# A change to a kernel

A Trainium2 kernel in Tile for eight cores. Each change is traced through the code before it is run; then its result is given, and at the end why.

## The inputs

From the reference program:

~~~python
D_MODEL = 1024
BATCH = 1
SEQ = 128
DEPTH = 2
DEC_BATCH = 1
DEC_SEQ = 1024
PAST_LEN = 256
GRID_W = 64
N_EVEN = (DEPTH + 1) // 2
N_ODD = DEPTH // 2
A_WIDTH = D_MODEL // 2
HEAD_DIM = 64
N_HEADS_A = A_WIDTH // HEAD_DIM
WIN_H_MAX = 8
WIN_W = 16
B_WIDTH = D_MODEL - A_WIDTH
POOL_WINDOWS = (2, 4, 8, 16)
N_POOL = len(POOL_WINDOWS)
POOL_GROUP = B_WIDTH // N_POOL
C_WIDTH = D_MODEL
CONV_K = 31
D_FF = 2816
FFN_CONV_K = 3
N_MOD = 6
Q_BLOCK = 128
EPS = 1e-6
NEG_INF = -1e30
kernel_name = "hybrid_natten_pool_conformer_dit_step"
_drawn_inputs = setup_float32
def setup_float32(seed: int = 0) -> dict:
    key = jax.random.key(0)
    ks = jax.random.split(key, 32)
    f32 = jnp.float32
    def nrm(k, shape, s):
        return jax.random.normal(k, shape, f32) * s
    def gain(k, shape):
        return 1.0 + 0.02 * jax.random.normal(k, shape, f32)
    D = D_MODEL
    return {
        "x_prompt": nrm(ks[0], (BATCH, SEQ, D), 1.0),
        "x_sample": nrm(ks[1], (DEC_BATCH, DEC_SEQ, D), 1.0),
        "cache_k": nrm(ks[2], (DEC_BATCH, N_EVEN, PAST_LEN, N_HEADS_A, HEAD_DIM), 1.0),
        "cache_v": nrm(ks[3], (DEC_BATCH, N_EVEN, PAST_LEN, N_HEADS_A, HEAD_DIM), 1.0),
        "c": nrm(ks[4], (DEC_BATCH, D), 1.0),
        "c_ctx": nrm(ks[5], (D,), 1.0),
        "norm_mix": gain(ks[6], (DEPTH, D)),
        "norm_ffn": gain(ks[7], (DEPTH, D)),
        "w_mod": nrm(ks[8], (DEPTH, D, N_MOD * D), 0.5 * D ** -0.5),
        "b_mod": nrm(ks[9], (DEPTH, N_MOD * D), 0.02),
        "w_in_ab": nrm(ks[10], (N_EVEN, D, 3 * A_WIDTH + B_WIDTH), D ** -0.5),
        "q_gain": gain(ks[11], (N_EVEN, HEAD_DIM)),
        "k_gain": gain(ks[12], (N_EVEN, HEAD_DIM)),
        "rpb": nrm(ks[13], (N_EVEN, N_HEADS_A, 2 * WIN_H_MAX - 1, 2 * WIN_W - 1), 0.1),
        "pool_w": nrm(ks[14], (N_EVEN, N_POOL, POOL_GROUP, POOL_GROUP), POOL_GROUP ** -0.5),
        "pool_scale": gain(ks[15], (N_EVEN, B_WIDTH)),
        "w_out_ab": nrm(ks[16], (N_EVEN, A_WIDTH + B_WIDTH, D), (A_WIDTH + B_WIDTH) ** -0.5),
        "conv_pw1": nrm(ks[17], (N_ODD, D, 2 * C_WIDTH), D ** -0.5),
        "conv_dw": nrm(ks[18], (N_ODD, CONV_K, C_WIDTH), CONV_K ** -0.5),
        "conv_dw_b": nrm(ks[19], (N_ODD, C_WIDTH), 0.02),
        "conv_ln_g": gain(ks[20], (N_ODD, C_WIDTH)),
        "conv_ln_b": nrm(ks[21], (N_ODD, C_WIDTH), 0.02),
        "conv_pw2": nrm(ks[22], (N_ODD, C_WIDTH, D), C_WIDTH ** -0.5),
        "ffn_w_in": nrm(ks[23], (DEPTH, D, 2 * D_FF), D ** -0.5),
        "ffn_conv_w": nrm(ks[24], (DEPTH, FFN_CONV_K, 2 * D_FF), FFN_CONV_K ** -0.5),
        "ffn_conv_b": nrm(ks[25], (DEPTH, 2 * D_FF), 0.02),
        "ffn_w_out": nrm(ks[26], (DEPTH, D_FF, D), D_FF ** -0.5),
    }
def setup_float32(seed=0):
    import zlib
    import numpy as np
    out = dict(_drawn_inputs(seed))
    spreads = {}
    factors = {'cache_k': 16.342,
     'cache_v': 14.204,
     'norm_mix': 2.806,
     'norm_ffn': 6.423,
     'q_gain': 8.0,
     'k_gain': 9.862,
     'rpb': 64.0,
     'pool_scale': 8.0,
     'conv_dw_b': 24.15,
     'conv_ln_g': 200.0,
     'conv_ln_b': 191.179,
     'ffn_conv_b': 7.008}
    for name, (base, spread) in spreads.items():
        noise = np.random.default_rng([zlib.crc32(name.encode()), seed]).standard_normal(out[name].shape)
        drawn = base * np.exp(spread * noise) if base else spread * noise
        out[name] = __import__('jax').numpy.asarray(drawn.astype(out[name].dtype))
    for name, factor in factors.items():
        out[name] = (out[name] * factor).astype(out[name].dtype)
    return out
def setup_inputs():
    return {k: jnp.asarray(v).astype(jnp.bfloat16) for k, v in setup_float32(0).items()}
~~~

## The kernel

This version passes the check below. Parts that the changes do not touch are left out, as marked.

~~~python
import contextlib
import ml_dtypes
import numpy as np
from concourse import bass, mybir
from concourse.expressions import smax, smin
BF = mybir.dt.bfloat16
F32 = mybir.dt.float32
A = mybir.AluOpType
AF = mybir.ActivationFunctionType
ET = mybir.EngineType
G = [list(range(8))]
EPS = 1e-6
NEG = -1e30
W = 148
WI = 146
SEGS = ((0, 0, 130), (1, 130, 148))
EDGES = (0, 129, 130, 147)
ALL = ("core_a", "core_b", "hbm")
LNEXP = "natural_log_exp_and_others"
ARS = "abs_reciprocal_sqrt_and_small"
SILU = "silu_and_others"
def input_shard_spec():
    return {
        "cache_k": (None, None, None, ALL, None),
        "cache_v": (None, None, None, ALL, None),
        "rpb": (None, ALL, None, None),
        "c": (None, ALL),
        "c_ctx": (ALL,),
        "w_mod": (None, ALL, None),
    }
def band_tables():
    tab = np.zeros((4, 128, 6, 128), np.float32)
    def window(n, w):
        m = np.zeros((n, n), np.float64)
        for t in range(n):
            lo = min(max(t - w // 2, 0), n - 1)
            hi = min(max(t - w // 2 + w - 1, 0), n - 1)
            m[lo : hi + 1, t] = 1.0 / (hi - lo + 1)
            m[t, t] -= 1.0
        return m
    for g, w in enumerate((2, 4, 8, 16)):
        full = window(512, w)
        tab[g, :, 0] = full[0:128, 128:256]
        tab[g, :, 1] = full[128:256, 128:256]
        tab[g, :, 2] = full[256:384, 128:256]
        tab[g, :, 3] = full[0:128, 0:128]
        tab[g, :, 4] = full[384:512, 384:512]
        tab[g, :, 5] = window(128, w)
    return tab.astype(ml_dtypes.bfloat16)
def select_tables():
    sel = np.zeros((8, 128, 2, W), np.float32)
    for p in range(8):
        s = min(max(128 * p - 1, 0), 894)
        for j in range(130):
            c = s + j - 128 * p + 1
            if 0 <= c <= 129:
                sel[p, j % 128, j // 128, c] = 1.0
        t = min(max(16 * p - 1, 0), 110)
        for j in range(18):
            c = t + j - 16 * p + 1
            if 0 <= c <= 17:
                sel[p, 2 + j, 1, 130 + c] = 1.0
    return sel.astype(ml_dtypes.bfloat16)
def const_blob():
    col = np.arange(64)
    cs = np.clip(col - 8, 0, 48)
    ok = (col[None, :] >= cs[:, None]) & (col[None, :] < cs[:, None] + 16)
    vneg = np.where(ok, 0.0, NEG)
    flip = np.zeros((128, 128))
    flip[0:64] = np.tile(np.eye(64)[::-1], (1, 2))
    parts = [
        np.eye(128),
        np.kron(np.eye(2), np.ones((64, 64))),
        np.concatenate([vneg, vneg], 0),
        flip,
        np.tile(np.eye(32), (4, 1)),
    ]
    return np.concatenate(parts, 1).astype(ml_dtypes.bfloat16)
def kernel(tc, ins, outs):
    nc = tc.nc
    edge_np = np.ones((8, 4), np.float32)
    edge_np[0, 0] = edge_np[0, 2] = 0.0
    edge_np[7, 1] = edge_np[7, 3] = 0.0
    em_np = np.zeros((8, W), np.float32)
    for i, c in enumerate(EDGES):
        em_np[:, c] = (1.0 - edge_np[:, i]) * 1e19
    c_blob = nc.inline_tensor(const_blob(), name="c_blob")
    c_edge = nc.inline_tensor(edge_np, name="c_edge")
    c_em = nc.inline_tensor(em_np.astype(ml_dtypes.bfloat16), name="c_em")
    c_band = nc.inline_tensor(np.ascontiguousarray(np.repeat(band_tables(), 2, 0)), name="c_band")
    c_sel = nc.inline_tensor(select_tables(), name="c_sel")
    rpbs = nc.dram_tensor("rpb_pad", [15, 128], BF)
    def dep(inst, name, sync=True):
        cls = mybir.DependencyClass.Sync if sync else mybir.DependencyClass.NoSync
        tc.add_manual_dep(inst, name, mybir.DependencyInfo(cls, mybir.DependencyReason.DATA), reason="order")
    with contextlib.ExitStack() as es:
        P1 = es.enter_context(tc.sbuf_pool(name="persist", bufs=1))
        RING = es.enter_context(tc.sbuf_pool(name="ring", bufs=21))
        early = es.enter_context(contextlib.ExitStack())
        WK = early.enter_context(tc.sbuf_pool(name="work", bufs=3))
        psum = {}
        def psum_phase(name, **bufs):
            if "es" in psum:
                psum["es"].close()
            psum["es"] = contextlib.ExitStack()
            pool = psum["es"].enter_context(tc.psum_pool(name=name, bufs=8, reuse_waits="tile"))
            psum["pool"] = pool
            psum["bufs"] = bufs
        def mm(shape, dt=F32, tag="mm"):
            return psum["pool"].tile(shape, dt, tag=tag, name=tag, bufs=psum["bufs"][tag])
        def P(shape, dt, name, tag=None):
            return P1.tile(shape, dt, name=name, tag=tag or name)
        es.enter_context(tc.manual_schedule(engines={ET.PE}))
        ordered = es.enter_context(contextlib.ExitStack())
        ordered.enter_context(tc.manual_schedule(engines={ET.Activation, ET.DVE}))
        psum_phase("psA", mm=8)
        wq = []
        gates = []
        smalls = []
        def wload(srcs):
            t = RING.tile([128, 8, 256], BF, tag="w", name="w")
            for dst, src in srcs(t):
# ... lines 123 to 127 left out
                gates.clear()
                wq.append(last.ins.name)
            for _ in range(min(2, len(smalls))):
                smalls.pop(0)()
            return t
        def kchunk(src2d, c0, k0=0, nk=8):
            def f(t):
                cols = slice(c0, c0 + 256) if isinstance(c0, int) else bass.ds(c0, 256)
                v = src2d[k0 * 128 : (k0 + nk) * 128, cols].rearrange("(k p) n -> p k n", p=128)
                yield t[:, 0:4, :], v[:, 0:4, :]
                yield t[:, 4:nk, :], v[:, 4:nk, :]
            return wload(f)
        def mchunk(l, c0, parts=2):
            def f(t):
                v, n = t[:].rearrange("p k n -> p (k n)"), 2048 // parts
                for i in range(parts):
                    yield v[:, i * n : i * n + n], ins["w_mod"][l, :, c0 + i * n : c0 + i * n + n]
            return wload(f)
        rows = {}
        def rowset(name, n):
            t = P([n, 128], BF, "row_" + name)
            state = [0]
            def add(eng, key, ap2d):
                m = ap2d.shape[0]
                eng.dma_start(out=t[state[0] : state[0] + m, :], in_=ap2d)
                rows[key] = (name, state[0])
                state[0] += m
            return t, add
        def kp(ap):
            return ap.rearrange("l (k p) -> (l k) p", p=128)
# ... lines 158 to 172 left out
        def table(name, *after):
            i = nc.scalar.preload_act_table_set(name)
            for a in after:
                dep(i.ins, a.ins.name, sync=False)
            return i
# ... lines 178 to 209 left out
        for l in range(2):
            fct.append((P([128, 128], BF, f"fcr0_{l}"), P([48, 128], BF, f"fcr1_{l}")))
        def load(out, in_):
            smalls.append(lambda: nc.sync.dma_start(out=out, in_=in_))
        def row(add, key, ap):
            smalls.append(lambda: add(nc.sync, key, ap))
        nc.sync.dma_start(out=rpbs[:], in_=rp[:])
        for nm in ("q_gain", "k_gain"):
# ... lines 218 to 235 left out
        def warm(n, cols=512):
            p = mm([128, 512], tag="mm" if "mm" in psum["bufs"] else "op")
            for _ in range(n):
                nc.tensor.matmul(p[:, 0:cols], ones128, ones[:, 0:cols], start=True, stop=True)
        warm(8)
        pars = {}
        def transpose_rows(name, t):
            n = t.shape[0]
            p = mm([128, n], BF, tag="mm" if "mm" in psum["bufs"] else "tp")
            nc.tensor.transpose(p[:], t[:], ident[0:n, 0:n])
            par = P([128, n], F32, "par_" + name)
            nc.vector.tensor_copy(par[:], p[:])
            pars[name] = par
        def pcol(key, i=0, n=1):
            name, r = rows[key]
            return pars[name][:, r + i : r + i + n]
# ... lines 252 to 263 left out
        def modmm(ps, i0, t, n=16):
            for m in range(n):
                nc.tensor.matmul(
                    ps[:, i0 + m, :],
                    t[:, m // 2, (m % 2) * 128 : (m % 2) * 128 + 128],
                    sc[:],
                    start=True,
                    stop=True,
                )
        def modsum(dst, every, bias, between=lambda: None):
            n = dst.shape[1]
            nc.vector.tensor_reduce(
                out=dst.rearrange("p j t -> p (j t)"),
                in_=every[:].rearrange("p r j t -> p (j t) r"),
                axis=mybir.AxisListType.X,
                op=A.add,
            )
            between()
            nc.vector.tensor_tensor(out=dst, in0=dst, in1=bias.unsqueeze(2).broadcast_to([128, n, 2]), op=A.add)
        def coll(dst, src, **kw):
            with tc.collective(replica_groups=G, shared_outs=[dst], sems=1) as cc:
                inc = cc.remote_dma_broadcast_einops(dst, src, remote_sem=cc.sems[0], **kw)
                cc.wait_inc(cc.sems[0], inc, acquire=[dst])
        def gather(dst, src, pat):
            coll(dst[:], src[:], repeat=pat)
        def a2a(dst, src):
            coll(dst[:], src[:], rearrange="R p S f -> S p R f")
        mod = [P([128, 48, 2], F32, "mod0"), P([128, 48, 2], F32, "mod1")]
        def winc(part):
            return [kchunk(ins["w_in_ab"][0], part * 512 + c * 256) for c in range(2)]
# ... lines 294 to 312 left out
        sqs = [WK.tile([128, 2, W], BF, tag="sq2", name="sq2", bufs=4) for _ in range(4)]
# ... lines 314 to 322 left out
        def rsq(dst, src, e=eps):
            return nc.scalar.activation(dst, src, AF.Abs_reciprocal_sqrt, bias=e[:])
# ... lines 325 to 328 left out
        def xnorm(k2, eng):
            eng.tensor_tensor(
                out=xr[:, 2 * k2 : 2 * k2 + 2, :],
                in0=x0[:, 2 * k2 : 2 * k2 + 2, :],
                in1=rs0[:].unsqueeze(1).broadcast_to([128, 2, W]),
                op=A.mult,
            )
# ... lines 336 to 339 left out
        for j0, n in ((0, 8), (8, 7)):
# ... lines 341 to 344 left out
            )
            pms.append((pm, j0, n))
        band = P([128, 6, 128], BF, "band")
        edge = P([128, 4], F32, "edge")
        emask = P([1, W], BF, "emask")
        modsum(mod[0][:, 0:16, :], every0, pcol("b_mod0", 0, 16), lambda: xnorm(1, nc.vector))
        xnorm(2, nc.vector)
        def mod_scale(l, chunk, gname, name):
            t = P([128, 8, 2], F32, name)
            g = pcol(gname, 8 * l, 8).unsqueeze(2).broadcast_to([128, 8, 2])
            nc.vector.scalar_tensor_tensor(
                out=t[:], in0=mod[l][:, 8 * chunk : 8 * chunk + 8, :], scalar=1.0, in1=g, op0=A.add, op1=A.mult
            )
            return t
# ... lines 359 to 362 left out
        def ctx_bc(t, k0):
            return t[:, k0 : k0 + 8, 1:2].broadcast_to([128, 8, 17])
# ... lines 365 to 398 left out
        kg = P([128, 1], F32, "kg")
        def proj(chunks, hs, mids=None):
            ps = [mm([128, 2, WI]) for _ in range(2)]
            n = len(hs) * 8
            for i in range(n):
                for f in (mids or {}).get(i, ()):
                    f()
                h, k = hs[i // 8], i % 8
                for p_, w in zip(ps, chunks):
                    for j in range(2):
                        nc.tensor.matmul(
# ... lines 410 to 417 left out
        def head_sq(ps):
            sq = WK.tile([128, 2, WI], BF, tag="qsq", name="qsq", bufs=4)
            nc.scalar.activation(sq[:], ps[:], AF.Square)
            return sq
        def head_scale(sq):
            s2 = mm([128, 2 * WI])
            nc.tensor.matmul(s2[:], blk, sq[:].rearrange("p j w -> p (j w)"), start=True, stop=True)
            rr = WK.tile([128, 2, WI], F32, tag="qr", name="qr", bufs=3)
            r = rr[:].rearrange("p j w -> p (j w)")
            head_scale.last = rsq(r, s2[:], eps64)
            return rr
        def slots(t, pair, e):
            return t[:, 4 * pair : 4 * pair + 4, :].rearrange("p (t e) w -> p t e w", e=2)[:, :, e, :]
        def k_out(pair, ps, rr):
            for e in range(2):
                o = 64 * e
                w = nc.vector.scalar_tensor_tensor(
                    out=slots(sndk, pair, e),
                    in0=ps[o : o + 64],
                    scalar=kg[o : o + 64],
                    in1=rr[o : o + 64],
                    op0=A.mult,
                    op1=A.mult,
                )
            return w
        qf = [WK.tile([128, 2, WI], F32, tag="qf", name="qf", bufs=2) for _ in range(2)]
        def q_scale(pair, ps, rr):
            nc.vector.scalar_tensor_tensor(out=qf[pair][:], in0=ps[:], scalar=qg[:], in1=rr[:], op0=A.mult, op1=A.mult)
        def q_hi(pair, copy):
            for e in range(2):
                o = 64 * e
                copy[e](slots(sndq, pair, e)[o : o + 64], qf[pair][o : o + 64])
        def q_lo(pair):
            for e in range(2):
                o, u = 64 * e, 64 - 64 * e
                w = nc.vector.tensor_tensor(
                    out=slots(sndq, pair, e)[u : u + 64],
                    in0=qf[pair][o : o + 64],
                    in1=slots(sndq, pair, e)[o : o + 64],
                    op=A.subtract,
                )
            return w
        def one(w, hs, mids=None):
            ps = mm([128, 2, WI])
            n = len(hs) * 8
# ... lines 463 to 481 left out
        kch = P([128, 2, 128], BF, "kch")
        nc.vector.tensor_scalar(out=qg[:], in0=pcol("q_gain"), scalar1=1.0, scalar2=None, op0=A.mult)
        nc.vector.tensor_scalar(out=kg[:], in0=pcol("k_gain"), scalar1=8.0, scalar2=None, op0=A.mult)
        def k_fin():
            krr = [head_scale(q) for q in ksq]
            for pair in range(2):
                k_out(pair, kps[pair], krr[pair])
        def q_fin(pair, ps, sq):
            q_scale(pair, ps, head_scale(sq))
            q_hi(pair, (nc.gpsimd.tensor_copy, nc.scalar.copy if pair else nc.gpsimd.tensor_copy))
            if pair:
                bias(1, 0)
                bias(1, 1)
            return q_lo(pair)
        def bias(i, e):
            pm, j0, n = pms[i]
            p = slice(64 * e, 64 * e + 64)
            nc.scalar.copy(mbig[p, j0 + e : j0 + e + n, :], pm[p, 0:n, :])
        q0 = one(winq[0], (h0, h0l), {5: [k_fin]})
        q0sq = head_sq(q0)
        bias(0, 0)
        cB = es.enter_context(contextlib.ExitStack())
        cc = cB.enter_context(
            tc.collective(
                replica_groups=G, shared_outs=[rcvq[:], rcvk[:], rcvv[:], everyb[:], kvall[:], rcv2[:]], sems=5
            )
        )
        inc = cc.remote_dma_broadcast_einops(
            rcvk[0:64], sndk[:], remote_sem=cc.sems[4], rearrange="R p S f -> S p R f"
        )
        cc.wait_inc(cc.sems[4], inc, acquire=[rcvk[0:64]])
        q1 = one(winq[1], (h0, h0l), {5: [lambda: q_fin(0, q0, q0sq)]})
        bias(0, 1)
        q1sq = head_sq(q1)
        snd_w = []
        vps = proj(winv, (h0,), {2: [lambda: snd_w.append(q_fin(1, q1, q1sq))]})
        inc = cc.remote_dma_broadcast_einops(rcvq[:], sndq[:], remote_sem=cc.sems[0], rearrange="R p S f -> S p R f")
        cc.wait_inc(cc.sems[0], inc, acquire=[rcvq[:]])
        for w in (
            nc.gpsimd.tensor_copy(mint[0:64, 0:8, :], mbig[0:64, 3:11, :]),
# ... lines 522 to 524 left out
        wmb = [mchunk(0, 2048)]
        wmb.append(mchunk(0, 4096))
        for pair, ps in enumerate(vps):
            for e in range(2):
                copy = nc.scalar.copy if e else nc.vector.tensor_copy
                copy(slots(sndv, pair, e)[64:128], ps[64 * e : 64 * e + 64])
        pps = proj(winp, (h0,))
        pts = []
        for pair, ps in enumerate(pps):
            pt = WK.tile([128, 2, WI], BF, tag="pt", name="pt", bufs=2)
            (nc.scalar.copy if pair else nc.vector.tensor_copy)(pt[:], ps[:])
            pts.append(pt)
        pdw = mm([128, 8, 32], BF)
        for m in range(8):
# ... lines 539 to 542 left out
        for t in range(2):
            nc.tensor.transpose(p[:, t, :], kc_raw[:, t].rearrange("p e d -> p (e d)"), ident)
        nc.scalar.copy(kch[:], p[:])
        for pair, pt in enumerate(pts):
            p2 = mm([128, 2, WI])
            for j in range(2):
                nc.tensor.matmul(p2[:, j, :], poolw[:, 2 * pair + j, :], pt[:, j, :], start=True, stop=True)
            for j in range(2):
                t = 2 * pair + j
                for e in range(2):
# ... lines 553 to 556 left out
                    else:
                        v_w = nc.vector.tensor_scalar(out=dst, in0=src, scalar1=sc_, scalar2=None, op0=A.mult)
        table(LNEXP, v_act)
        inc = cc.remote_dma_broadcast_einops(
            rcvv[:], sndv[:], remote_sem=cc.sems[1], rearrange="R p S f -> S p R f"
        )
        cc.wait_inc(cc.sems[1], inc, acquire=[rcvv[:]])
        wm1 = [mchunk(1, 2048 * j) for j in range(3)]
        psum_phase("psB", tp=2, op=2, big=2)
        woutc = []
        def woutchunk(c0):
            def f(t):
                v = ins["w_out_ab"][0, :, c0 : c0 + 256].rearrange("(w k p) n -> w p k n", w=2, p=64)
                yield t[0:64, :, :], v[0]
                yield t[64:128, :, :], v[1]
            return wload(f)
        for c in range(4):
            woutc.append(woutchunk(c * 256))
        kdup = nc.gpsimd.tensor_copy(rcvk[64:128], rcvk[0:64])
        dep(kdup.ins, snd_w[0].ins.name, sync=False)
# ... lines 577 to 582 left out
        snd2 = P([128, 8, W], BF, "snd2", tag="snd2")
        for c0, c1 in ((0, 1), (129, 131), (147, 148)):
            nc.vector.memset(snd2[:, :, c0:c1], 0.0)
        vt = P([128, 9, 192], BF, "vt", tag="gt")
        nc.gpsimd.memset(vt[:, :, 128:192], 1.0)
        def blk_info(c):
            if c == 8:
                return None, 0, 0, 0, 128
            s0 = min(max(2 * c - 4, 0), 8) // 2
            interior = 2 <= c <= 5
            nk = 576 if interior else 512
            j0 = 0 if interior else 2 * s0 - 2 * c + 7
            return interior, s0, nk, j0, nk + 256
# ... lines 596 to 612 left out
        def rowmax(c, sp):
            nmx = WK.tile([128, 1], F32, tag="nmx", name="nmx")
            nc.vector.tensor_reduce(
                out=nmx[:], in_=sp[:, 0 : blk_info(c)[4]], axis=mybir.AxisListType.X, op=A.max, negate=True
            )
            return nmx
        def expo(c, sp, nmx):
            tot = blk_info(c)[4]
            pe = WK.tile([128, 832], BF, tag="pe", name="pe")
            nc.scalar.activation(pe[:, 0:tot], sp[:, 0:tot], AF.Exp, bias=nmx[:])
            return pe
        def pieces(c):
            interior, s0, nk, jb, tot = blk_info(c)
            if c == 8:
                return [(0, 128, vt[:, 8, 64:192])]
            out = [(i * 128, 128, vt[:, s0 + i, 64:192]) for i in range(4)]
            out += [(nk + 128 * t, 128, vcr[:, t, :]) for t in range(2)]
            if interior:
                out.append((512, 64, vt[0:64, s0 + 4, 64:192]))
            return out
        def transposes(c, pe):
            pc = pieces(c)
            n = len(pc)
            tp = mm([128, 7, 128], BF, "tp")
            for i, (o, m, _) in enumerate(pc):
                nc.tensor.transpose(tp[:, i, :], pe[:, o : o + 128], ident)
            return tp, n
        def spread(a, copy):
            tp, n = a
            pT = WK.tile([128, 7, 128], BF, tag="pT", name="pT", bufs=3)
            copy(pT[:, 0:n, :], tp[:, 0:n, :])
            return pT
        def weighted(c, pT, op):
            pc = pieces(c)
            for i, (o, m, v) in enumerate(pc):
                nc.tensor.matmul(op, v, pT[0:m, i, :], start=(i == 0), stop=(i == len(pc) - 1))
        def finish(op, dst):
            k = op.shape[1]
            ln = WK.tile([128, 2, 128], F32, tag="dln", name="dln", bufs=2)
            nc.scalar.activation(ln[64:128, 0:k], op[64:128], AF.Ln)
            den = WK.tile([64, 2, 128], F32, tag="den", name="den", bufs=2)
            nc.scalar.activation(den[:, 0:k], ln[64:128, 0:k], AF.Exp, scale=-1.0)
            o, r = op[0:64], den[:, 0:k]
            if dst.shape[-1] == 16:
                o = o.rearrange("p k (r c) -> p (k r) c", c=16)
                r = r.rearrange("p k (r c) -> p (k r) c", c=16)
            return nc.vector.tensor_tensor(out=dst, in0=o, in1=r, op=A.mult)
        def pooled(b0, b1, p):
            for b in range(b0, b1):
# ... lines 662 to 667 left out
                else:
                    terms = [(b - 1, 0), (b, 1), (b + 1, 2)]
                for i, (sb, bt) in enumerate(terms):
                    nc.tensor.matmul(
                        p[:, b - b0, :], vt[:, sb, 0:64], band[:, bt, :], start=(i == 0), stop=(i == len(terms) - 1)
                    )
        def values(c0, c1, copy):
            p = mm([128, 4, 128], BF, "tp")
            for b in range(c0, c1):
                src = rcvv[:, b, 0:128] if b < 8 else vp[:].rearrange("p r c -> p (r c)")
                nc.tensor.transpose(p[:, b - c0, :], src, ident)
            copy(vt[:, c0:c1, 0:128], p[:, 0 : c1 - c0, :])
        wp = P([128, 8, 4, 8], F32, "wp")
        dep(nc.gpsimd.memset(wp[:], 0.0).ins, vp_w.ins.name, sync=False)
# ... lines 682 to 689 left out
        def diag(m):
            return nc.gpsimd.tensor_tensor(
                out=dg[:, m],
                in0=i4.unsqueeze(1).broadcast_to([128, 32, 32]),
                in1=wp[:, m].rearrange("p g i -> p (g i)").unsqueeze(2).broadcast_to([128, 32, 32]),
                op=A.mult,
            )
# ... lines 697 to 708 left out
        for i in range(9):
# ... lines 710 to 713 left out
            if i + 1 < 9:
                pe_[i + 1] = expo(i + 1, sp[i + 1], nm[i + 1])
            pT[i] = spread(tp, nc.scalar.copy if i in (1, 4, 7) else nc.vector.tensor_copy)
            if i == 0:
                values(0, 4, nc.vector.tensor_copy)
            if i == 1:
                values(4, 8, nc.scalar.copy)
            if i == 1:
                modmm(psb, 16, wmb[1])
# ... lines 723 to 727 left out
            for c in (i - 1,) if i < 8 else (7, 8):
# ... lines 729 to 739 left out
                if i == 8 and c == 7:
                    pp.append(mm([64, 5, 128], tag="big"))
                    pooled(4, 9, pp[1])
                    nc.scalar.copy(snd2[64:128, :, 131:147], pp[1][:, 4, :].rearrange("p (r c) -> p r c", c=16))
            if i == 5:
                values(8, 9, nc.scalar.copy)
                p = mm([128, 64], BF, "tp")
                nc.tensor.transpose(p[:], kc[:].rearrange("p r c -> p (r c)"), ident[0:64, 0:64])
                nc.scalar.copy(kvo[:, 0:64], p[:])
                nc.scalar.copy(kvo[:, 64:128], vt[:, 8, 64:128])
                inc = cc.remote_dma_broadcast_einops(
                    everyb[:], mineb[:], remote_sem=cc.sems[2], repeat="R p j t -> S p R j t"
                )
                inc += cc.remote_dma_broadcast_einops(
                    kvall[:], kvo[:], remote_sem=cc.sems[2], repeat="R p f -> S p R f"
                )
                cc.wait_inc(cc.sems[2], inc, acquire=[everyb[:], kvall[:]])
        nc.vector.tensor_copy(snd2[64:128, 4:8, 1:129], pp[1][:, 0:4, :])
        table(ARS)
        ordered.close()
        early.close()
        WK = es.enter_context(tc.sbuf_pool(name="work2", bufs=1))
        def halos(t):
            w = [
                nc.vector.tensor_copy(t[:, 1:8, 130:131], t[:, 0:7, 146:147]),
                nc.vector.tensor_copy(t[:, 0:7, 147:148], t[:, 1:8, 131:132]),
                nc.vector.tensor_copy(t[:, 0:7, 129:130], t[:, 1:8, 1:2]),
                nc.vector.tensor_copy(t[:, 1:8, 0:1], t[:, 0:7, 128:129]),
            ]
            gates.extend(i.ins.name for i in w)
        pre0 = [kchunk(ins["ffn_w_in"][0], c + 256 * j) for j in range(3) for c in (0, 2816)]
        assert not smalls
        halos(snd2)
        inc = cc.remote_dma_broadcast_einops(rcv2[:], snd2[:], remote_sem=cc.sems[3], rearrange="R p S f -> S p R f")
        cc.wait_inc(cc.sems[3], inc, acquire=[rcv2[:]])
        cB.close()
        trig = cc.last_trigger.ins.name
# ... lines 777 to 781 left out
        mineb1 = P([128, 48, 2], F32, "mineb1")
        nc.scalar.copy(mineb1[:], psb1[:])
        transpose_rows("c", rowc)
        fcw = []
        for l in range(2):
# ... lines 787 to 789 left out
            nc.tensor.transpose(p0[:, 128:176], fct[l][1][:], ident[0:48, 0:48])
            nc.scalar.copy(ft[:], p0[:])
            fcw.append(ft)
        em1 = P([128, 2, 2], F32, "em1")
        for side in range(2):
            i = nc.gpsimd.tensor_scalar(
                out=em1[:, side, :], in0=edge[:, side : side + 3 : 2], scalar1=-1.0, scalar2=None, op0=A.add
            )
            dep(i.ins, trig, sync=False)
        def quads(l, j):
            return fcw[l][:, 44 * j : 44 * j + 44].rearrange("p (h m) -> p m h", h=2)[:, 0:2, :]
        wsum, kedge = [], []
        for l in range(2):
# ... lines 803 to 805 left out
            nc.gpsimd.tensor_tensor(out=s_[:], in0=s_[:], in1=quads(l, 2), op=A.add)
            wsum.append(s_)
            k_ = P([128, 2, 2, 2, 2], F32, f"kedge{l}")
            for side in range(2):
                for m in range(2):
# ... lines 811 to 815 left out
                    )
            kedge.append(k_)
        warm(2)
        modsum(mod[0][:, 16:48, :], everyb, pcol("b_mod0", 16, 32))
        A0f = mod_scale(0, 4, "norm_ffn", "A0f")
        class Norm:
            def __init__(self, Asc, l, bchunk, lo, hi, masked, name):
# ... lines 823 to 825 left out
                for ty, s0, s1 in SEGS:
                    s0, s1 = max(s0, lo), min(s1, hi)
                    nc.gpsimd.tensor_copy(
                        self.Bf[:, :, s0:s1],
                        mod[l][:, 8 * bchunk : 8 * bchunk + 8, ty : ty + 1].broadcast_to([128, 8, s1 - s0]),
                    )
                if masked:
                    for i, c in enumerate(EDGES):
                        nc.gpsimd.tensor_scalar(
                            out=self.Bf[:, :, c : c + 1],
                            in0=self.Bf[:, :, c : c + 1],
                            scalar1=edge[:, i : i + 1],
                            scalar2=None,
                            op0=A.mult,
                        )
                self.ss = None
                self.sq = []
            def feed(self, x, k):
                lo, hi, n = self.lo, self.hi, self.n
                if self.ss is None:
                    self.xA = P([128, 8, W + 2], BF, "xA_" + self.name, tag="xA")
                    nc.gpsimd.tensor_copy(
# ... lines 848 to 852 left out
                sq = WK.tile([128, W], BF, tag="sqn", name="sqn", bufs=4)
                nc.scalar.activation(sq[:, 0:n], x[:, k, lo:hi], AF.Square, scale=1.0 / 32)
                for ty, s0, s1 in SEGS:
                    s0, s1 = max(s0, lo), min(s1, hi)
                    dst, src, a = self.xA[:, k, s0:s1], x[:, k, s0:s1], self.A[:, k, ty : ty + 1]
                    if k < 7 and ty == (k + 1) % 2:
                        nc.scalar.activation(dst, src, AF.Identity, scale=a)
                    else:
                        e = nc.vector if k >= 6 else nc.gpsimd
                        e.tensor_scalar(out=dst, in0=src, scalar1=a, scalar2=None, op0=A.mult)
                self.sq.append((k, sq))
            def stat(self, keep):
                while len(self.sq) > keep:
                    k, sq = self.sq.pop(0)
                    nc.tensor.matmul(
                        self.ss[:, 0 : self.n], ones128, sq[:, 0 : self.n],
                        start=(k == 0 and not self.masked), stop=(k == 7),
                    )
            def first(self, tiles, keep):
                n = self.n
                self.tiles = [mm([128, n + 2]) for _ in tiles]
                for k in range(8):
                    if k in keep:
                        self.stat(keep[k])
                    for ps, (w, c) in zip(self.tiles, tiles):
                        nc.tensor.matmul(
                            ps[:], w[:, k, c : c + 128], self.xA[:, k, self.lo : self.hi + 2],
                            start=(k == 0), stop=(k == 7),
                        )
            def finish(self):
# ... lines 883 to 886 left out
                wb = P([128, 4, 2], F32, "wb_" + self.name, tag="wb")
                for i, ps in enumerate(self.tiles):
                    nc.scalar.copy(wb[:, i, :], ps[:, n : n + 2])
                self.wb = wb
                if self.masked:
                    w4 = wb[:].rearrange("p (m h) s -> p m h s", h=2)
                    self.cb4 = P([128, 2, 2, 2], F32, "cb4_" + self.name, tag="cb4")
                    def bias():
                        nc.vector.tensor_tensor(
                            out=self.cb4[:], in0=w4, in1=wsum[self.l][:].unsqueeze(3).broadcast_to([128, 2, 2, 2]),
                            op=A.mult,
                        )
                        nc.vector.tensor_tensor(
                            out=self.cb4[:], in0=self.cb4[:],
                            in1=quads(self.l, 3).unsqueeze(3).broadcast_to([128, 2, 2, 2]), op=A.add,
                        )
# ... lines 903 to 923 left out
        def residual(dst, x, ps, m, l, chunk, plo, phi):
            for ty, s0, s1 in SEGS:
                s0, s1 = max(s0, plo), min(s1, phi)
                w = nc.vector.scalar_tensor_tensor(
                    out=dst[:, m, s0:s1],
                    in0=ps[:, s0 - plo : s1 - plo],
                    scalar=mod[l][:, 8 * chunk + m, ty : ty + 1],
                    in1=x[:, m, s0:s1],
                    op0=A.mult,
                    op1=A.add,
                )
            return w
        def group_mm(tiles, h, lo, hi, outer):
            ps = [mm([128, hi - lo]) for _ in tiles]
            order = [(k, i) for k in range(8) for i in range(len(tiles))]
            if not outer:
                order = [(k, i) for i in range(len(tiles)) for k in range(8)]
            for k, i in order:
                w, c = tiles[i]
                nc.tensor.matmul(ps[i][:], w[:, k, c : c + 128], h[:, k, lo:hi], start=(k == 0), stop=(k == 7))
            return ps
        Gs = P([128, 8, 212], BF, "Gs", tag="snd1")
        dep(nc.gpsimd.memset(Gs[:, :, 208:212], 0.0).ins, trig, sync=False)
        GR = ((0, 3), (3, 6), (6, 8))
        sx_, hx = [], []
        def halo_tiles(i, tag):
            m0, m1 = GR[i]
            n = (m1 - m0) * 48 + (32 if i == 0 else 0)
            sx_.append(P([128, n], BF, f"sx{i}"))
            hx.append(P([128, 10, n], BF, f"hx{i}", tag=tag))
            return nc.gpsimd.memset(hx[i][:, 0:10:9, :], 0.0)
        dep(halo_tiles(0, "rcv1").ins, trig, sync=False)
# ... lines 956 to 962 left out
        def quad(wa, wg):
            return [(wa, 0), (wg, 0), (wa, 128), (wg, 128)]
        def ffn(l, h, name, n_, pre, late=None):
            pre = list(pre)
            fw = fcw[l]
            table(SILU, n_.last)
# ... lines 969 to 976 left out
            def gate_tile(mt, pa, pg):
                cv = []
                for half, ps in ((0, pa), (1, pg)):
                    ch = half * 22 + mt
                    t = WK.tile([128, WI], BF, tag=f"cv{half}", name="cv", bufs=6)
# ... lines 982 to 995 left out
                    if half and mt % 2 == 0:
                        u = WK.tile([128, WI], BF, tag="u", name="u", bufs=3)
# ... lines 998 to 1003 left out
                    if mt < 2:
                        for side, cols in ((0, slice(0, 131, 130)), (1, slice(127, 146, 18))):
                            nc.gpsimd.tensor_tensor(
                                out=t[:, cols], in0=t[:, cols], in1=ce4[:, side, mt, half, :], op=A.add
                            )
                    cv.append(t)
                sl = WK.tile([128, WI], BF, tag="sl", name="sl", bufs=5)
                i = nc.scalar.activation(sl[:], cv[0][:], AF.Silu)
# ... lines 1012 to 1014 left out
            for j in range(11):
                wa = pre.pop(0) if pre else kchunk(ins["ffn_w_in"][l], j * 256)
                wg = pre.pop(0) if pre else kchunk(ins["ffn_w_in"][l], 2816 + j * 256)
                if j == 0:
                    ps = n_.ts
                    gate_tile(0, ps[:, 0], ps[:, 1])
                else:
                    p4 = group_mm(quad(wa, wg), h, 0, W, True) if j == 1 else None
                    for sub in range(2):
                        ps = (
# ... lines 1025 to 1032 left out
            for mc in range(4):
                ws = [kchunk(ins["ffn_w_out"][l], mc * 256, kb, min(8, 22 - kb)) for kb in (0, 8, 16)]
                def part(sub, ps, ks, mid=None):
                    for k in ks:
                        if k == 11 and mid:
                            mid()
                        nc.tensor.matmul(
                            ps[:],
                            ws[k // 8][:, k % 8, sub * 128 : sub * 128 + 128],
                            gt[:, k, :],
                            start=(k == 0),
                            stop=(k == 21),
                        )
# ... lines 1046 to 1052 left out
                else:
                    for sub in range(2):
                        m = 2 * mc + sub
                        part(sub, pp2[sub], range(22), (lambda: late(m)) if late else None)
                        yield m, pp2[sub]
        n_f0.first(quad(*pre0[0:2]), {2: 1, 4: 0})
        h = n_f0.finish()
        Bg = WK.tile([128, 8, 4, 206], BF, name="Bg", tag="Bg")
# ... lines 1061 to 1064 left out
        cc = cC.enter_context(
            tc.collective(replica_groups=G, shared_outs=[every1[:]] + [x[:] for x in hx], sems=4)
        )
        inc = cc.remote_dma_broadcast_einops(
            every1[:], mineb1[:], remote_sem=cc.sems[0], repeat="R p j t -> S p R j t"
        )
        cc.wait_inc(cc.sems[0], inc, acquire=[every1[:]])
        modsum(mod[1][:], every1, pcol("b_mod1", 0, 48))
        A1m = mod_scale(1, 1, "norm_mix", "A1m")
# ... lines 1074 to 1086 left out
        for c in range(4):
            wa1.append(kchunk(ins["conv_pw1"][0], c * 256))
            wg1.append(kchunk(ins["conv_pw1"][0], 1024 + c * 256))
        n_m1.first(quad(wa1[0], wg1[0]), {2: 1, 4: 0})
        h1 = n_m1.finish()
        table(SILU, n_m1.last)
        hb_t = P([128, 2, 2], F32, "hb")
        def first_glu(m, pa, pg):
# ... lines 1095 to 1097 left out
            th = WK.tile([128, WI], F32, tag="th", name="th", bufs=2)
            for ty, d0, s0, n in ((0, 16, 0, 128), (1, 176, 130, 16)):
# ... lines 1100 to 1103 left out
                nc.vector.tensor_scalar(
                    out=pa[:, v], in0=pa[:, v], scalar1=wb[:, 2 * m, ty : ty + 1], scalar2=None, op0=A.add
                )
                nc.vector.scalar_tensor_tensor(
                    out=Gs[:, m, d0 : d0 + n], in0=th[:, v], scalar=1.0, in1=pa[:, v], op0=A.add, op1=A.mult
                )
        def glu(m, pa, pg):
            th = WK.tile([128, WI], F32, tag="th", name="th", bufs=2)
            t = nc.scalar.activation(th[:], pg[:, 0:WI], AF.Tanh, scale=0.5)
            for d0, s0, n in ((16, 0, 128), (176, 130, 16)):
                w = nc.vector.scalar_tensor_tensor(
                    out=Gs[:, m, d0 : d0 + n], in0=th[:, s0 : s0 + n], scalar=1.0, in1=pa[:, s0 : s0 + n],
                    op0=A.add, op1=A.mult,
                )
            return t, w
        def send(i):
            m0, m1 = GR[i]
            v = sx_[i][:, 0 : (m1 - m0) * 48].rearrange("p (m t e) -> p m t e", t=3, e=16)
            for j, c in enumerate((16, 128, 176)):
                w = nc.vector.tensor_copy(v[:, :, j, :], Gs[:, m0:m1, c : c + 16])
            inc = cc.remote_dma_broadcast_einops(
                hx[i][:, 1:9, :], sx_[i][:], remote_sem=cc.sems[1 + i], repeat="R p f -> S p R f"
            )
            return inc, w
        def receive(i, inc):
            cc.wait_inc(cc.sems[1 + i], inc, acquire=[hx[i][:]])
            m0, m1 = GR[i]
            for off, js, c, st in ((0, slice(1, 3), 0, 160), (2, slice(0, 3, 2), 144, 48)):
                v = hx[i][:, bass.ds(vpid + off, 1), 0 : (m1 - m0) * 48]
                v = v.rearrange("p o (m t e) -> p (o m) t e", t=3, e=16)
                d = Gs[:, m0:m1, c : c + 16]
                dst = bass.AP(d.tensor, d.offset, [d.ap[0], d.ap[1], [st, 2], [1, 16]])
                nc.vector.tensor_copy(dst, v[:, :, js, :])
        dve, act, pool = nc.vector.tensor_copy, nc.scalar.copy, nc.gpsimd.tensor_copy
        todo = [[(j // 4, j % 4) for j in range(16)] for _ in GR]
        def shifts(i, pat):
            m0, m1 = GR[i]
            for ch in pat:
                g, t = todo[i].pop(0)
                q = (g + t) % 4
                e = {"d": dve, "a": act, "p": pool}[ch]
                e(Bg[32 * q : 32 * q + 32, m0:m1, g, :], Gs[32 * g : 32 * g + 32, m0:m1, t : t + 206])
        ordered2 = es.enter_context(contextlib.ExitStack())
        ordered2.enter_context(tc.manual_schedule(engines={ET.Activation, ET.DVE, ET.Pool}))
        p4 = group_mm(quad(wa1[1], wg1[1]), h1, 1, 147, True)
        ps = n_m1.ts
# ... lines 1150 to 1152 left out
        def pw1(m):
            o = (m % 2) * 128
            ps = (
                p4[2 * m - 4 : 2 * m - 2]
                if m < 4
                else group_mm([(wa1[m // 2], o), (wg1[m // 2], o)], h1, 1, 147, False)
            )
            return glu(m, ps[0], ps[1])
        pw1(2)
        inc0, w = send(0)
        gates.append(w.ins.name)
        wp2.append(kchunk(ins["conv_pw2"][0], 512))
        pw1(3)
        pw1(4)
# ... lines 1167 to 1172 left out
        inc2, w = send(2)
        gates.append(w.ins.name)
        wp2.append(kchunk(ins["conv_pw2"][0], 768))
        pre1 = [kchunk(ins["ffn_w_in"][1], c + 256 * j) for j in range(3) for c in (0, 2816)]
        shifts(0, "apddadpdddadd")
# ... lines 1178 to 1188 left out
        def lnsum(m):
            for d, x in ((mu, xcv), (ssq, sq8)):
                nc.tensor.matmul(
                    d, ones128, x[:, m, :], start=(m == 0 and d is mu), stop=(m == 7), skip_group_check=True
                )
        xe = hx[0][:, :, 144:176].rearrange("p r (m e) -> p r m e", e=4)
        pool(x2[:, :, 0:131:130], xe[:, bass.ds(gpid, 1), :, 2:4].rearrange("p o m e -> p (o m) e"))
        pool(x2[:, :, 129:148:18], xe[:, bass.ds(gpid + 2, 1), :, 0:2].rearrange("p o m e -> p (o m) e"))
        n_f1 = Norm(A1f, 1, 3, 0, W, True, "f1")
        for m in range(8):
            ps = mm([128, 178])
            for i in range(8):
                for g in range(4):
                    nc.tensor.matmul(
                        ps[32 * g : 32 * g + 32, :],
                        dg[:, m, 8 * g + i, :],
                        Bg[:, m, g, 4 * i : 4 * i + 178],
                        start=(i == 0),
                        stop=(i == 7),
                        tile_position=(0, 32 * g),
                    )
            b = pcol("dw_b", m)
            for c0, c1, o in ((0, 130, 0), (130, 148, 30)):
                if m in (4, 5, 7):
                    nc.vector.tensor_scalar(
                        out=xcv[:, m, c0:c1], in0=ps[:, c0 + o : c1 + o], scalar1=b, scalar2=None, op0=A.add
                    )
                else:
                    nc.scalar.activation(xcv[:, m, c0:c1], ps[:, c0 + o : c1 + o], AF.Identity, bias=b)
            nc.scalar.activation(sq8[:, m, :], xcv[:, m, :], AF.Square, scale=1.0 / 32)
            if m == 6:
                lnsum(0)
                lnsum(1)
                lnsum(2)
        for m in range(3, 7):
            lnsum(m)
        warm(1)
        lnsum(7)
        warm(10)
        mus = P([128, W], F32, "mus")
        nc.vector.tensor_scalar(out=mus[:], in0=mu, scalar1=1.0 / 1024, scalar2=None, op0=A.mult)
        msq = P([128, W], F32, "msq")
        nc.scalar.activation(msq[:], mu, AF.Square, scale=1.0 / 1024)
        rv = P([128, W], F32, "rv")
        nc.vector.tensor_tensor(out=rv[:], in0=ssq, in1=msq[:], op=A.subtract)
        nc.vector.tensor_scalar(out=rv[:], in0=rv[:], scalar1=0.0, scalar2=None, op0=A.max)
        last = rsq(rv[:], rv[:])
        table(SILU, last)
        cen = WK.tile([128, 8, W], F32, name="cen", tag="Bg")
        cb_ = P([128, 8, W], BF, "cenb", tag="snd1")
        hc = P([128, 8, W], BF, "hc", tag="h")
        def center(k2):
            kk2 = slice(2 * k2, 2 * k2 + 2)
            e = nc.gpsimd if k2 >= 2 else nc.vector
            e.tensor_tensor(
                out=cen[:, kk2, :],
                in0=xcv[:, kk2, :],
                in1=mus[:].unsqueeze(1).broadcast_to([128, 2, W]),
                op=A.subtract,
            )
        def normed(k2):
            for k in (2 * k2, 2 * k2 + 1):
                nc.vector.scalar_tensor_tensor(
                    out=cb_[:, k, :], in0=cen[:, k, :], scalar=pcol("ln_g", k), in1=rv[:], op0=A.mult, op1=A.mult
                )
        for k2 in (0, 2, 3):
            center(k2)
        for k2 in range(4):
            normed(k2)
            if k2 == 0:
                center(1)
            for k in (2 * k2, 2 * k2 + 1):
                last = nc.scalar.activation(hc[:, k, :], cb_[:, k, :], AF.Silu, bias=pcol("ln_b", k))
        table(ARS, last)
        ordered2.close()
        x3 = P([128, 8, W], F32, "x3", tag="xb")
        for m0 in (0, 4):
            tiles = [(wp2[m // 2], (m % 2) * 128) for m in range(m0, m0 + 4)]
            for m, ps in zip(range(m0, m0 + 4), group_mm(tiles, hc, 0, W, m0 == 0)):
                residual(x3, x2, ps, m, 1, 2, 0, W)
                n_f1.feed(x3, m)
            n_f1.stat(4)
        n_f1.first(quad(*pre1[0:2]), {2: 2, 4: 0})
        h = n_f1.finish()
        xo = P([128, 8, W], BF, "xo", tag="rcv2")
        xoc = P([128, 8, 16], BF, "xoc")
        chunks = {1: (0, 2), 3: (2, 4), 5: (4, 6), 7: (6, 8)}
        alls, allc = {}, {}
        fours = WK.tile([32, 4, 8, 128], BF, name="allc", tag="Bg")
        for i, (m, tag) in enumerate(((1, "snd1"), (3, "rcv1"), (5, "xA"), (7, "Bf"))):
            alls[m] = P([128, 8, 256], BF, f"alls{m}", tag=tag)
            allc[m] = fours[:, i]
        cc = es.enter_context(
            tc.collective(
                replica_groups=G, shared_outs=[t[:] for t in alls.values()] + [fours[:]], sems=4
            )
        )
        emit_late = []
        def emit(m):
            c0 = max(a for a, b in chunks.values() if a <= m)
            if m == c0:
                emit.s = WK.tile([128, 256], BF, tag="fin_s", name="fin_s", bufs=3)
            o = (m - c0) * 128
            p = mm([128, 128], BF)
            nc.tensor.transpose(p[:], xo[:, m, 1:129], ident)
            nc.scalar.copy(emit.s[:, o : o + 128], p[:])
            if m not in chunks:
                return
            n = m + 1 - c0
            p = mm([128, 128], BF)
            nc.tensor.transpose(p[0 : 16 * n, :], xoc[:, c0 : m + 1, :].rearrange("p m c -> p (m c)"), ident)
            fin_c = WK.tile([32, 128], BF, tag="fin_c", name="fin_c", bufs=3)
            nc.scalar.copy(fin_c[0 : 16 * n, :], p[0 : 16 * n, :])
            sem = cc.sems[list(chunks).index(m)]
            inc = cc.remote_dma_broadcast_einops(
                alls[m][:], emit.s[:, 0 : n * 128], remote_sem=sem, repeat="R p f -> S p R f"
            )
            inc += cc.remote_dma_broadcast_einops(
                allc[m], fin_c[0 : 16 * n, :], remote_sem=sem, repeat="R p f -> S p R f"
            )
            if emit_late:
                emit_late.pop()()
            emit_late.append(lambda: store(m, c0, n, sem, inc))
        def store(m, c0, n, sem, inc):
            cc.wait_inc(sem, inc, acquire=[alls[m][:], allc[m]])
            f0, f1 = c0 * 128, (m + 1) * 128
            nc.sync.dma_start(out=outs[1][0, :, f0:f1].rearrange("(r p) f -> p r f", p=128), in_=alls[m][:])
            for i in range(n):
                nc.sync.dma_start(
                    out=outs[0][0, :, f0 + i * 128 : f0 + i * 128 + 128].rearrange("(r c) f -> c r f", c=16),
                    in_=allc[m][16 * i : 16 * i + 16],
                )
        for i in range(2):
            w = nc.sync.dma_start(out=outs[2 + i][0, 0], in_=kvall[:, :, 64 * i : 64 * i + 64])
            dep(w.ins, n_f1.last.ins.name)
        def late(m):
            for i in (0, 1) if m == 2 else (m - 1,):
                emit(i)
        for m, ps in ffn(1, h, "f1", n_f1, pre1, late=late):
            residual(xo, x3, ps, m, 1, 5, 1, 147)
            nc.vector.tensor_copy(xoc[:, m, :], xo[:, m, 131:147])
        emit(7)
        emit_late.pop()()
        psum["es"].close()
~~~

## The check

Each version is built for the chip and then run in the instruction-level simulator with its race detector on. The run must end, and the outputs must be finite and agree with the reference within bounds. A version can fail by a data race, a semaphore race, a deadlock, NaN or inf, wrong values, a read of memory that it has not written, or a refusal by the build. The simulator fills memory that was never written with NaN and refuses most reads of bytes that still belong to an earlier tile. Tile gives a tile its slot at its first write; tiles of one tag take their slots in the order in which the code first writes them, while other ready work may be reordered; a deadlock over slots is found when the kernel is built.

## Change 1, to the kernel above

~~~diff
--- before.py
+++ after.py
@@ -3,6 +3,7 @@
 import numpy as np
 from concourse import bass, mybir
 from concourse.expressions import smax, smin
+from concourse.replica_groups import get_cc_xor_peer_info
 BF = mybir.dt.bfloat16
 F32 = mybir.dt.float32
 A = mybir.AluOpType
@@ -1283,34 +1284,39 @@
                 replica_groups=G, shared_outs=[t[:] for t in alls.values()] + [fours[:]], sems=4
             )
         )
-        emit_late = []
         def emit(m):
             c0 = max(a for a, b in chunks.values() if a <= m)
-            if m == c0:
-                emit.s = WK.tile([128, 256], BF, tag="fin_s", name="fin_s", bufs=3)
             o = (m - c0) * 128
             p = mm([128, 128], BF)
             nc.tensor.transpose(p[:], xo[:, m, 1:129], ident)
-            nc.scalar.copy(emit.s[:, o : o + 128], p[:])
+            nc.scalar.copy(alls[max(m, c0 + 1)][:, 0, o : o + 128], p[:])
             if m not in chunks:
                 return
             n = m + 1 - c0
             p = mm([128, 128], BF)
             nc.tensor.transpose(p[0 : 16 * n, :], xoc[:, c0 : m + 1, :].rearrange("p m c -> p (m c)"), ident)
-            fin_c = WK.tile([32, 128], BF, tag="fin_c", name="fin_c", bufs=3)
-            nc.scalar.copy(fin_c[0 : 16 * n, :], p[0 : 16 * n, :])
-            sem = cc.sems[list(chunks).index(m)]
-            inc = cc.remote_dma_broadcast_einops(
-                alls[m][:], emit.s[:, 0 : n * 128], remote_sem=sem, repeat="R p f -> S p R f"
-            )
-            inc += cc.remote_dma_broadcast_einops(
-                allc[m], fin_c[0 : 16 * n, :], remote_sem=sem, repeat="R p f -> S p R f"
-            )
-            if emit_late:
-                emit_late.pop()()
-            emit_late.append(lambda: store(m, c0, n, sem, inc))
-        def store(m, c0, n, sem, inc):
-            cc.wait_inc(sem, inc, acquire=[alls[m][:], allc[m]])
+            nc.scalar.copy(allc[m][0 : 16 * n, 0, :], p[0 : 16 * n, :])
+        def send_out():
+            for arm in tc.SwitchCoreId([ET.Pool]):
+                node, r = arm.node_id_4, arm.logical % 8
+                first = arm.logical - r
+                to = get_cc_xor_peer_info(arm.logical, r, node_id_4=node) if r else None
+                total = sum(
+                    get_cc_xor_peer_info(first + q, q, node_id_4=node).peer_dma_mask.bit_count() for q in range(1, 8)
+                )
+                if to is None:
+                    cc.wait_entry_barrier(synchronizes=[alls[m][:, 1:8] for m in chunks])
+                for i, m in enumerate(chunks):
+                    if to is not None:
+                        for t in (alls[m], allc[m]):
+                            cc.remote_dma(
+                                t[:, r, :], t[:, 0, :], remote_sem=cc.sems[i],
+                                pid=to.peer_pid, routing_id=to.peer_routing_id, dma_engine_mask=to.peer_dma_mask,
+                            )
+                    else:
+                        cc.wait_inc(cc.sems[i], 2 * total, acquire=[alls[m][:, 1:8], allc[m][:, 1:8]])
+        def store(m):
+            c0, n = chunks[m][0], 2
             f0, f1 = c0 * 128, (m + 1) * 128
             nc.sync.dma_start(out=outs[1][0, :, f0:f1].rearrange("(r p) f -> p r f", p=128), in_=alls[m][:])
             for i in range(n):
@@ -1328,5 +1334,7 @@
             residual(xo, x3, ps, m, 1, 5, 1, 147)
             nc.vector.tensor_copy(xoc[:, m, :], xo[:, m, 131:147])
         emit(7)
-        emit_late.pop()()
+        send_out()
+        for m in chunks:
+            store(m)
         psum["es"].close()
~~~

### Trace

1. The hunks, in order.
 - An import adds `get_cc_xor_peer_info`.
 - `emit_late`, the `fin_s` tiles and the `fin_c` tiles go. Each core now copies its sample block to `alls[max(m, c0 + 1)][:, 0, o : o + 128]` and its prompt block to `allc[m][0 : 16 * n, 0, :]`.
 - Two `remote_dma_broadcast_einops` calls per chunk and the `wait_inc` in `store` go.
 - `send_out` adds a Pool switch over core ids, with `remote_dma` in some arms, and `wait_entry_barrier` and `wait_inc` in another. It uses `cc.sems[0..3]`.
 - `store(m)` keeps its reads of all of `alls[m]` and of `allc[m]` but has no wait of its own. The tail calls `send_out()`, then four stores.

2. Indices of the local copies. `chunks` is {1:(0,2), 3:(2,4), 5:(4,6), 7:(6,8)}.
 - For m = 0, `c0` is 0, the target is `alls[1]` and o = 0. For m = 1 the target is `alls[1]` and o = 128.
 - For m = 4, `c0` is 4, the target is `alls[5]` and o = 0. For m = 7, `c0` is 6, the target is `alls[7]` and o = 128.
 Every key exists, and slot 0's 256 columns are filled by two 128-column copies. For m = 1, 3, 5, 7, n is 2, so 32 rows of `allc[m][0:32, 0, :]` are filled. `n = 2` in `store` agrees. These indices close.

3. Operand legality. The copies run on ScalarE, read BF16 PSUM and write BF16 SBUF. A narrow read from PSUM is allowed at element alignment. Transposes write BF16 to PSUM in even, unit-step runs (128 columns). Pool only issues remote DMAs from SBUF here. The Pool copies and PSUM rule is not involved.

4. Are the tagged slots free for the earlier local write? `alls[1]` uses `snd1`, last held by `cb_`, which the Silu loop reads. `alls[3]` uses `rcv1`, last held by `hx[0]`, read by the two `pool(x2...)` copies. `alls[5]` and `alls[7]` use `xA` and `Bf`, held by `n_f1`. `fours` uses `Bg`, last held by `cen`, read in `normed`. The readers visible in print come before `emit(0)` in the code. Part of `finish` and `ffn` is left out, so the remaining `Bf` readers are unseen. Nothing printed makes a cycle with the new local write.

5. Who sends to whom? `arm.logical % 8` is r, and the call is `get_cc_xor_peer_info(arm.logical, r, ...)`. Read as an exclusive or, logical 5 with distance 5 gives 0, logical 1 with 1 gives 0, and logical 7 with 7 gives 0. So cores 1 to 7 each target core 0, and core 0 has `to = None`. Core r writes `t[:, r, :]` there from its own `t[:, 0, :]`. On core 0, slot 0 is its own block and slots 1 to 7 are the peers' blocks. The r order matches `(r p) f -> p r f` and `(r c) f -> c r f`. Core 0's data layout closes.

6. Semaphore amounts on core 0. For chunk i, seven senders make two transfers each. The wait is `2 * total`, where `total` sums `bit_count()` of the masks for q = 1 to 7. With a mask of b bits per peer, this would be met exactly if each remote DMA adds one per engine in its mask. Each chunk has its own semaphore, so increments of chunk 1 cannot satisfy chunk 3. The amount `remote_dma` adds is builder behaviour not printed, so only the consistent shape of the count is established. On cores 1 to 7 no arm waits and no remote increment arrives, so they do not hang at `wait_inc`.

7. Could a peer write into core 0 before its slots are released? `wait_entry_barrier(synchronizes=[alls[m][:, 1:8] ...])` appears only in the core 0 arm and does not name `allc`. All five tiles are in `shared_outs`. Whether `remote_dma` itself waits for the receiver's ready signal is not shown. A race on the `fours` bytes, earlier those of `cen`, is possible but not established.

8. What does `store` read on a core other than 0? Take core 3, m = 1.
 - Writes under the name `alls[1]`: ScalarE fills `[:, 0, 0:256]`. The arm with r = 3 sends to core 0; it writes `[:, 3, :]` in core 0's SBUF, not in core 3's. By step 5 no core targets core 3.
 - Read: `in_=alls[m][:]`, all of slots 0 to 7, 4096 bytes per partition. Only bytes 0 to 511 are new. Bytes 512 to 4095 have no write under this tile's name.
 Is the DMA restricted to core 0? `for m in chunks: store(m)` is outside the `SwitchCoreId` loop, so all eight cores run it.

9. What do those bytes hold? In `snd1` the last holder was `cb_`, [128, 8, 148] BF16, 8 × 148 × 2 = 2368 bytes. Before it `Gs` took 8 × 212 × 2 = 3392 bytes. So part of slots 1 to 7 on core 3 holds `cb_` or `Gs` bytes, and bytes 3392 to 4095 hold something older or nothing. The same applies to `allc[m][16 * i : 16 * i + 16]`: slots 1 to 7 lie over `cen` bytes in the `Bg` slot.

10. Does anything cover those reads? Before the change, the broadcast filled all eight slots on every core and `wait_inc(... acquire=[alls[m][:], allc[m]])` ran on every core. The new `wait_inc` acquires `[:, 1:8]`, but only in the core 0 arm. It may satisfy the build's view of one traced program, yet it does not place data in cores 1 to 7. If only core 0's output were compared, its values could still be right, but the check also refuses the read itself on the other cores.

11. The remaining places. Each `cc.sems[i]` index is 0 to 3 with `sems=4`. The `kvall` stores are unchanged. Removing `fin_s` and `fin_c` reduces space. Sends happen after `emit(7)`, so all slot 0 copies precede them in the code.

12. Weighing. The certain finding, on every schedule, is that cores 1 to 7 store slots 1 to 7 of `alls` and `allc`, which nothing on those cores has written under those tiles. The entry barrier's omission of `allc` is only possible and depends on unseen behaviour. Core 0's own path appears consistent. The forecast is a refusal of a read of another tile's or unwritten bytes. The main doubt is whether the simulator judges those cores' final stores.

Verdict before the run: it reads memory that it has not written, or goes out of bounds (chance of passing: 32 in 100).

### Result

The version read memory that it had not written, or went out of bounds.

~~~text
concourse.bass_interp.WorkerFailure: Worker process crashed during simulation: 8 (exit code 1)
Worker 8 raised RuntimeError: Attempt to read data for sbuf tensor alls1_3277 (id: 360) accessed memory that's potentially conflicting with
- Gs_1166 (line 113, id: 157)
- cenb_3055 (line 113, id: 340)
~~~

## Trying a fix

Step 8 found this fault: the read of `alls1` is the `alls[1]` store outside the switch, and `Gs` and `cenb` are step 9's earlier `snd1` holders. Only core 0 receives, so its arm must own every store, those of `allc` too, issued by the switch's engine, Pool.

~~~diff
--- before.py
+++ after.py
@@ -1316,10 +1316,11 @@
                     else:
                         cc.wait_inc(cc.sems[i], 2 * total, acquire=[alls[m][:, 1:8], allc[m][:, 1:8]])
+                        store(m)
         def store(m):
             c0, n = chunks[m][0], 2
             f0, f1 = c0 * 128, (m + 1) * 128
-            nc.sync.dma_start(out=outs[1][0, :, f0:f1].rearrange("(r p) f -> p r f", p=128), in_=alls[m][:])
+            nc.gpsimd.dma_start(out=outs[1][0, :, f0:f1].rearrange("(r p) f -> p r f", p=128), in_=alls[m][:])
             for i in range(n):
-                nc.sync.dma_start(
+                nc.gpsimd.dma_start(
                     out=outs[0][0, :, f0 + i * 128 : f0 + i * 128 + 128].rearrange("(r c) f -> c r f", c=16),
                     in_=allc[m][16 * i : 16 * i + 16],
@@ -1336,5 +1337,3 @@
         emit(7)
         send_out()
-        for m in chunks:
-            store(m)
         psum["es"].close()
~~~

Cores 1 to 7 no longer read slots 1 to 7, and on core 0 each store follows the `wait_inc` of its own arm, whose count covers all seven peers. New risks: a check of outputs on the other cores would find them unwritten, and Pool stores inside an arm may meet a build limit. The count from the masks and the absent `allc` in the entry barrier remain unproved. Success is somewhat more likely than not. Chance of passing: 62 in 100.

The patched version passed the check.

The pass confirms that moving the `alls` and `allc` stores into core 0's arm removes the refused read; the patched version was not run on a chip. It cures the fault. It gives up the `nc.sync` queue for these stores. The cause's "every store" is too wide: the `kvall` stores still run on all cores. No run tested the move to Pool alone. The entry barrier still leaves out `allc`, the place to look at next.

## Why change 1 failed

The rule is the check's: it refuses most reads, these stores' among them, of bytes that still belong to an earlier tile. A declared wait by itself fills none of them. `wait_inc` by default executes nothing; a dependent after the join waits for the largest count over the arms, and the join pads the other arms, so those cores pass it without data. Before the change, the broadcast protected these reads by filling the slots on each core. A chip would store stale bytes on seven cores. Whether that spoils a result depends on which cores' outputs are compared, which is not printed (not run).

The trace in hindsight. The forecast was right, and step 8 decided it. One false statement is in step 9: slots 1 to 7 of `allc[m]` "lie over `cen` bytes". `cen` is 8 × 148 × 4 = 4736 bytes and each `allc[m]` is 2048. So of `allc[5]` (bytes 4096 to 6143) only the first 640 bytes lie over it, and `allc[7]`, bytes 6144 to 8191, lies wholly beyond it, over the older `Bg` (13184 bytes). Step 6 left out the join's padding, which lets the later stores go on. Steps 5 and 6 took the peer map and the increment from names; the pass of the patched version supports both. Step 4 partly rested on left-out readers. The entry barrier of step 7, without `allc`, stands unchanged in the patched version, so it did not trip the simulator.

To carry over. When a broadcast to all cores becomes a gather to one, check that every later read of the gathered slots runs only on the receiving core, or on a core where something else has filled them, since a wait declared in that arm puts no data on the others.
